# A change to a kernel

A Trainium2 kernel in Tile for eight cores. Each change is traced through the code before it is run; then its result is given, and at the end why.

## The inputs

From the reference program:

~~~python
D_MODEL = 1024
BATCH = 1
SEQ = 1024
DEPTH = 1
PLE_DIM = 256
HEAD_DIM = 64
DIFF_HEADS = 4
DIFF_QK = 2 * HEAD_DIM
DIFF_V = 2 * HEAD_DIM
DIFF_WIDTH = DIFF_HEADS * DIFF_V
DIL_HEADS = 8
DIL_WIDTH = DIL_HEADS * HEAD_DIM
DIL_PATTERNS = ((128, 1), (512, 4), (2048, 16))
MIX_WIDTH = DIFF_WIDTH + DIL_WIDTH
Q_BLOCK = 128
NORM_EPS = 1e-6
MASK_VALUE = -1e30
IN_SPLIT_SIZES = (
    DIFF_HEADS * DIFF_QK,
    DIFF_HEADS * DIFF_QK,
    DIFF_WIDTH,
    DIL_WIDTH,
    DIL_WIDTH,
    DIL_WIDTH,
    MIX_WIDTH,
)
IN_WIDTH = sum(IN_SPLIT_SIZES)
IN_SPLIT_IDX = tuple(int(v) for v in np.cumsum(IN_SPLIT_SIZES)[:-1])
kernel_name = "hymba_diff_dilated_alibi_ple_encoder"
_drawn_inputs = setup_float32
def setup_float32(seed: int = 0) -> dict:
    key = jax.random.key(0)
    ks = jax.random.split(key, 20)
    f32 = jnp.float32
    def gain(k, n):
        return 1.0 + 0.02 * jax.random.normal(k, (DEPTH, n), f32)
    return {
        "x": jax.random.normal(ks[0], (BATCH, SEQ, D_MODEL), f32),
        "p": jax.random.normal(ks[1], (DEPTH, BATCH, SEQ, PLE_DIM), f32),
        "mix_norm_g": gain(ks[2], D_MODEL),
        "w_in": jax.random.normal(ks[3], (DEPTH, D_MODEL, IN_WIDTH), f32) * D_MODEL ** -0.5,
        "diff_q_norm_g": gain(ks[4], HEAD_DIM),
        "diff_k_norm_g": gain(ks[5], HEAD_DIM),
        "lambda_q1": 0.1 * jax.random.normal(ks[6], (DEPTH, HEAD_DIM), f32),
        "lambda_k1": 0.1 * jax.random.normal(ks[7], (DEPTH, HEAD_DIM), f32),
        "lambda_q2": 0.1 * jax.random.normal(ks[8], (DEPTH, HEAD_DIM), f32),
        "lambda_k2": 0.1 * jax.random.normal(ks[9], (DEPTH, HEAD_DIM), f32),
        "diff_sub_norm_g": gain(ks[10], DIFF_V),
        "dil_q_norm_g": gain(ks[11], HEAD_DIM),
        "dil_k_norm_g": gain(ks[12], HEAD_DIM),
        "w_out": jax.random.normal(ks[13], (DEPTH, MIX_WIDTH, D_MODEL), f32) * MIX_WIDTH ** -0.5,
        "ple_norm_g": gain(ks[14], D_MODEL),
        "w_ple_gate": jax.random.normal(ks[15], (DEPTH, D_MODEL, D_MODEL), f32) * D_MODEL ** -0.5,
        "w_ple_proj": jax.random.normal(ks[16], (DEPTH, PLE_DIM, D_MODEL), f32) * PLE_DIM ** -0.5,
    }
def setup_float32(seed=0):
    import zlib
    import numpy as np
    out = dict(_drawn_inputs(seed))
    spreads = {}
    factors = {'mix_norm_g': 4.633,
     'diff_q_norm_g': 8.0,
     'diff_k_norm_g': 8.0,
     'lambda_q1': 7.445,
     'lambda_k2': 8.0,
     'diff_sub_norm_g': 24.464,
     'dil_q_norm_g': 8.0,
     'dil_k_norm_g': 8.0,
     'ple_norm_g': 200.0,
     'p': 3.675,
     'w_ple_gate': 5.254,
     'w_ple_proj': 3.681}
    for name, (base, spread) in spreads.items():
        noise = np.random.default_rng([zlib.crc32(name.encode()), seed]).standard_normal(out[name].shape)
        drawn = base * np.exp(spread * noise) if base else spread * noise
        out[name] = __import__('jax').numpy.asarray(drawn.astype(out[name].dtype))
    for name, factor in factors.items():
        out[name] = (out[name] * factor).astype(out[name].dtype)
    return out
def setup_inputs():
    return {k: jnp.asarray(v).astype(jnp.bfloat16) for k, v in setup_float32(0).items()}
~~~

## The kernel

This version passes the check below. Parts that the changes do not touch are left out, as marked.

~~~python
from contextlib import ExitStack
import numpy as np
from concourse import mybir
import concourse.bass as bass
from concourse.libnrt import PhysicalAddress
from concourse.replica_groups import get_dma_mask_from_physical, logical_to_physical_core_id
F32 = mybir.dt.float32
F16 = mybir.dt.float16
BF = mybir.dt.bfloat16
AF = mybir.ActivationFunctionType
ALU = mybir.AluOpType
AX = mybir.AxisListType
G = [list(range(8))]
EPS = 1e-6
NEG = -60000.0
NT = 1056
def input_shard_spec():
    return {"p": (None, None, ("core_a", "core_b", "hbm"), None)}
def _tables():
    p = np.arange(128)[:, None].astype(np.float64)
    tabs = np.zeros((8, 128, NT))
    for c in range(8):
        sd = 2.0 ** (-2.0 * (c // 2 + 1))
        sl = 2.0 ** (-(c + 1.0))
        tabs[c, :, 0:128] = -2 * sd * np.maximum(p - np.arange(128)[None], 0)
        d = p - (np.arange(256)[None] - 64)
        t1 = np.where(np.abs(d) <= 64, -sl * np.abs(d), NEG)
        tabs[c, :, 128:384] = t1
        tabs[c, :, 384:448] = NEG
        tabs[c, :, 448:512] = t1[:, 64:128]
        tabs[c, :, 512:576] = t1[:, 128:192]
        tabs[c, :, 576:640] = NEG
        d = p + 128 - np.arange(384)[None]
        near, same = np.abs(d) <= 64, d % 4 == 0
        tabs[c, :, 640:1024] = np.where(near | same, -sl * 4 * np.abs(d) + np.log(2.0) * (near & same), NEG)
        a = tabs[c, :, 1024:1056].reshape(128, 8, 4)
        pos = np.arange(8)[None] * 128 + p
        a[:, :, 0] = sd * pos
        a[:, :, 1] = 1
        a[:, :, 2] = 1
        a[:, :, 3] = -sd * pos
    return tabs[:, :, 0:1024].astype(np.float16), tabs[:, :, 1024:].astype(np.float16)
def kernel(tc, ins, outs):
    nc = tc.nc
    x, w_in, out = ins["x"], ins["w_in"], outs[0]
    ident_d = nc.inline_tensor(np.eye(128, dtype=np.float16), name="ident_c")
    identb_d = nc.inline_tensor(np.eye(128).astype(mybir.dt.np(BF)), name="identb_c")
    tab_np, aug_np = _tables()
    tab_d = nc.inline_tensor(tab_np, name="bias_c")
    aug_d = nc.inline_tensor(aug_np, name="aug_c")
    pida = nc.scalar.partition_id()
    PEQ = {mybir.EngineType.PE}
    TAILQ = {mybir.EngineType.PE, mybir.EngineType.Activation, mybir.EngineType.DVE}
    with (
        tc.sbuf_pool(name="cst", bufs=1) as cst,
        tc.sbuf_pool(name="wk", bufs=2) as wk,
        tc.sbuf_pool(name="st", bufs=4) as st,
        tc.tile_pool(name="dr", bufs=1, space=bass.MemoryType.DRAM) as dr,
        ExitStack() as es,
    ):
        ident = cst.tile([128, 128], F16, name="ident")
        identb = cst.tile([128, 128], BF, name="identb")
        gb = cst.tile([128, 4, 64], BF, name="gb")
        x_ns = [cst.tile([128, 2, 1024], BF, name="x_n%d" % c, tag="xe%d" % c) for c in range(4)]
        def x_nat(t):
            return x_ns[t // 2][:, t % 2, :]
        w_r = cst.tile([128, 8, 448], BF, name="w_r")
        wf = cst.tile([128, 8, 448], F16, name="wf")
        xT = cst.tile([128, 8, 1024], BF, name="xT")
        xTr = cst.tile([128, 8, 128], BF, name="xTr")
        xo = cst.tile([128, 1024], BF, name="xo")
        gm = cst.tile([128, 8], BF, name="gm")
        tabs = cst.tile([128, 1024], F16, name="tabs")
        aug = cst.tile([128, 8, 4], F16, name="aug")
        xv = x[0].rearrange("(t p) d -> p t d", p=128)
        wv = w_in[0].rearrange("(k p) n -> p k n", p=128)
        def load_xT(q, t):
            q.dma_start_transpose(out=xT[:, :, t * 128:t * 128 + 128], in_=x[0][t * 128:t * 128 + 128, :])
        def load_gb(q, i):
            n = ["diff_q_norm_g", "diff_k_norm_g", "dil_q_norm_g", "dil_k_norm_g"][i]
            q.dma_start(out=gb[:, i, :], in_=ins[n].broadcast_to([128, 64]))
        def load_w(g, off):
            a, b = CG[g]
            nc.scalar.dma_start(out=w_r[:, :, a:b], in_=wv[:, :, bass.ds(off, b - a)])
        CG = [(0, 64), (64, 128), (128, 192), (192, 256), (256, 320), (320, 448)]
        nc.sync.dma_start(out=gm[:], in_=ins["mix_norm_g"][0].rearrange("(k p) -> p k", p=128))
        load_xT(nc.sync, 0)
        for g, off in enumerate((0, 512, 1536, 2048)):
            load_w(g, pida * 64 + off)
        load_xT(nc.sync, 1)
        load_xT(nc.sync, 2)
        nc.sync.dma_start(out=ident[:], in_=ident_d[:])
        load_w(4, pida * 64 + 2560)
        load_xT(nc.sync, 3)
        load_w(5, (pida // 2) * 128 + 1024)
        warm = cst.tile([128, 2], F32, name="warm")
        nc.vector.memset(warm[:], 0.0)
        nc.scalar.activation(warm[:, 1:2], warm[:, 0:1], AF.Exp)
        pid = nc.sync.partition_id()
        nc.sync.dma_start(out=aug[:], in_=aug_d[bass.ds(pid, 1)].rearrange("o p (t a) -> p (o t) a", a=4))
        load_xT(nc.sync, 4)
        for t in range(5, 8):
            nc.sync.dma_start(out=x_nat(t - 1), in_=xv[:, t - 1, :])
            load_xT(nc.sync, t)
        nc.sync.dma_start_transpose(out=xTr[:], in_=x[0][bass.ds(pid * 128, 128), :])
        nc.sync.dma_start(out=x_nat(7), in_=xv[:, 7, :])
        nc.sync.dma_start(out=xo[:], in_=x[0][bass.ds(pid * 128, 128), :])
        nc.sync.dma_start(out=tabs[:], in_=tab_d[bass.ds(pid, 1)].rearrange("o p w -> p (o w)"))
        gp8 = cst.tile([8, 128], BF, name="gp8")
        gsub = cst.tile([128, 1], BF, name="gsub")
        lamv = cst.tile([128, 4, 64], BF, name="lamv")
        p_n = cst.tile([128, 256], BF, name="p_n")
        wp = cst.tile([128, 2, 1024], BF, name="wp")
        wz_r = cst.tile([128, 8, 1024], BF, name="wz_r")
        wg_r = cst.tile([128, 8, 1024], BF, name="wg_r")
        wo = cst.tile([128, 8, 1024], BF, name="wo")
        for h in (1, 0):
            nc.sync.dma_start(out=wz_r[:, :, 512 * h:512 * h + 512], in_=wv[:, :, 3072 + 512 * h:3584 + 512 * h])
        def late_loads():
            nc.sync.dma_start(out=identb[:], in_=identb_d[:])
            nc.sync.dma_start(out=p_n[:], in_=ins["p"][0, 0])
            nc.sync.dma_start(out=gp8[:], in_=ins["ple_norm_g"][0].rearrange("(k p) -> k p", p=128))
            nc.sync.dma_start(out=wp[:], in_=ins["w_ple_proj"][0].rearrange("(k p) n -> p k n", p=128))
            nc.sync.dma_start(out=gsub[:], in_=ins["diff_sub_norm_g"][0].rearrange("(p o) -> p o", o=1))
            for i, n in enumerate(["lambda_q1", "lambda_k1", "lambda_q2", "lambda_k2"]):
                nc.sync.dma_start(out=lamv[:, i, :], in_=ins[n].broadcast_to([128, 64]))
            nc.sync.dma_start(out=wo[:], in_=ins["w_out"][0].rearrange("(k p) n -> p k n", p=128))
            load_wg(0)
        def load_wg(h):
            ks = slice(4 * h, 4 * h + 4)
            nc.sync.dma_start(out=wg_r[:, ks, :], in_=ins["w_ple_gate"][0].rearrange("(k p) n -> p k n", p=128)[:, ks, :])
        gmf = cst.tile([128, 8], F32, name="gmf")
        mhalf = cst.tile([128, 8], F32, name="mhalf")
        nc.vector.memset(mhalf[:], -0.5)
        ep4 = cst.tile([128, 2], F32, name="ep4")
        nc.vector.memset(ep4[:], EPS / 2048)
        mone = cst.tile([128, 1], F32, name="mone")
        nc.vector.memset(mone[:], -1.0)
        sgn = cst.tile([128, 1], F32, name="sgn")
        nc.vector.memset(sgn[:], 1.0)
        nc.vector.memset(sgn[64:96, :], -1.0)
        grow = cst.tile([128, 2, 64], F32, name="grow")
        NAT = cst.tile([128, 32, 128], F16, name="NAT")
        nc.vector.memset(NAT[:, :, 64:128], 0.0)
        nc.gpsimd.memset(NAT[:, 1:32:4, 96:97], 1.0)
        nc.gpsimd.memset(NAT[:, 3:32:4, 64:128:32], 1.0)
        QKn = cst.tile([128, 4, 1152], F16, name="QKn")
        QD, KD, QL, K1 = QKn[:, 0, 64:1088], QKn[:, 1, 64:1088], QKn[:, 2, 64:1088], QKn[:, 3, :]
        KDm = cst.tile([128, 1024], F16, name="KDm")
        QKc = cst.tile([128, 2, 4, 2, 128], F16, name="QKc")
        Kc = QKc[:, 1]
        nc.gpsimd.memset(QKn[:, 3, 0:64], 0.0)
        nc.gpsimd.memset(QKn[:, 3, 1088:1152], 0.0)
        NMPs = []
        for i in range(3):
            nmp = cst.tile([128, 2, 128], F16, name="nmp%d" % i)
            nc.vector.memset(nmp[:], 0.0)
            NMPs.append(nmp)
        V = cst.tile([128, 8, 193], F16, name="V")
        nc.gpsimd.memset(V[:, :, 192:193], 1.0)
        vd = dr.tile([1024, 64], F16, name="vd")
        od = dr.tile([1024, 66], F32, name="od")
        V1 = cst.tile([128, 9, 65], F16, name="V1")
        Vc = cst.tile([128, 2, 4, 65], F16, name="Vc")
        nc.gpsimd.memset(V1[0:64, 0, :], 0.0)
        nc.gpsimd.memset(V1[64:128, 8, :], 0.0)
        nc.gpsimd.memset(V1[:, :, 64:65], 1.0)
        nc.gpsimd.memset(Vc[:, :, :, 64:65], 1.0)
        ssx = cst.tile([128, 8], F32, name="ssx")
        epx = cst.tile([128, 8], F32, name="epx")
        def rsq(dst, src, scale, n):
            tmp = st.tile([128, n], F32, name="rsq_t%d" % n)
            nc.gpsimd.tensor_scalar(tmp[:], src, scale, EPS, ALU.mult, ALU.add)
            return nc.gpsimd.tensor_tensor(dst, tmp[:], mhalf[:, 0:n], ALU.pow)
        last = {}
        def tok(t):
            return slice(t * 128, t * 128 + 128)
        dgs, vs = {}, {}
        us, sqs, s4s, t4s, r4s, pqs = {}, {}, {}, {}, {}, {}
        def w_gain(g):
            a, b = CG[g]
            n = 8 if g < 5 else 5
            nc.vector.tensor_tensor(wf[:, 0:n, a:b], w_r[:, 0:n, a:b], gm[:, 0:n].unsqueeze(2).broadcast_to([128, n, b - a]), ALU.mult)
            for k in range(n, 8):
                nc.scalar.mul(wf[:, k, a:b], w_r[:, k, a:b], gmf[:, k:k + 1])
        def x_square(t):
            junk = wk.tile([128, 1024], BF, name="junk")
            nc.scalar.activation(junk[:], x_nat(t), AF.Square, accum_out=ssx[:, t:t + 1])
        def x_gram(t):
            dgs[t] = pt.tile([128, 512], F32, name="ST")[:, 0:128]
            for k in range(8):
                nc.tensor.matmul(dgs[t], xT[:, k, tok(t)], xT[:, k, tok(t)], start=(k == 0), stop=(k == 7), skip_group_check=True)
        def x_diag(t):
            dj = wk.tile([128, 128], F32, name="dj")
            nc.vector.scalar_tensor_tensor(dj[:], dgs[t], 1.0, ident[:], ALU.mult, ALU.mult,
                                           accum_out=ssx[:, t:t + 1])
        def x_stats(t):
            t4s[t] = st.tile([128, 5], F32, name="t4")
            nc.vector.tensor_scalar(t4s[t][:, 4:5], ssx[:, t:t + 1], 1.0 / 1024, EPS, ALU.mult, ALU.add)
            nc.vector.tensor_scalar(epx[:, t:t + 1], ssx[:, t:t + 1], EPS / 1024, EPS * EPS, ALU.mult, ALU.add)
        def qkv(t, groups):
            if t not in us:
                us[t] = p1.tile([128, 512], F32, name="qk", bufs=3)
            for a, b in groups:
                if a >= 256 and t not in vs:
                    vs[t] = p1.tile([128, 512], F32, name="v") if t % 2 == 0 else pt.tile([128, 512], F32, name="ST")
                o = vs[t][:, a - 256:b - 256] if a >= 256 else us[t][:, a:b]
                for k in range(8):
                    nc.tensor.matmul(o, xT[:, k, tok(t)], wf[:, k, a:b], start=(k == 0 and a in (0, 256)),
                                     stop=(k == 7 and b in (256, 448)), skip_group_check=True)
        def qk_square(t):
            sqs[t] = wk.tile([128, 4, 64], F32, name="sq")
            nc.scalar.activation(sqs[t][:], us[t][:, 0:256].rearrange("p (g d) -> p g d", g=4), AF.Square)
        def qk_s4(t):
            s4s[t] = st.tile([128, 4], F32, name="s4")
            nc.vector.tensor_reduce(s4s[t][:], sqs[t][:], AX.X, ALU.add)
        def qk_rstd(t):
            nc.vector.tensor_scalar(t4s[t][:, 0:4], s4s[t][:], 1.0 / 64, epx[:, t:t + 1], ALU.mult, ALU.add)
            r4s[t] = st.tile([128, 5], F32, name="r4")
            last["pool"] = nc.gpsimd.tensor_tensor(r4s[t][:], t4s[t][:], mhalf[:, 0:5], ALU.pow)
        def qk_norm(t):
            uv = us[t][:, 0:256].rearrange("p (a b d) -> p a b d", a=2, b=2)
            nv = NAT[:, 4 * t:4 * t + 4, 0:64].rearrange("p (a b) d -> p a b d", a=2)
            r = r4s[t][:, 0:4].rearrange("p (a b) -> p a b", a=2)
            nc.vector.tensor_tensor(nv[:, :, 1, :], uv[:, :, 1, :], r[:, :, 1].unsqueeze(2).broadcast_to([128, 2, 64]), ALU.mult)
            for a in range(2):
                nc.vector.scalar_tensor_tensor(nv[:, a, 0, :], uv[:, a, 0, :], r[:, a, 0:1], grow[:, a, :], ALU.mult, ALU.mult)
# ... lines 228 to 237 left out
        def flip(t):
            pqs[t] = po.tile([128, 8, 128], F16, name="po")
            for g in range(4):
                nc.tensor.transpose(pqs[t][:, g, :], NAT[:, 4 * t + g, :], ident[:])
        def k_evac(t):
            h, j = t // 4, t % 4 * 32
            nc.vector.tensor_copy(QKc[:, :, :, h, j:j + 32], pqs[t][:, 2:4, :].rearrange("q a (j c) -> q a c j", c=4))
        def q_evac(t):
            nc.scalar.copy(QKn[:, :, 64 + t * 128:192 + t * 128], pqs[t][:, 0:4, :])
        send = cst.tile([128, 8, 128], F16, name="send")
        sendl = cst.tile([128, 8, 64], F16, name="sendl")
        NM = cst.tile([128, 8, 2], F32, name="NM")
        O1 = cst.tile([128, 8, 65], F32, name="O1")
        OX = cst.tile([128, 8, 66], F32, name="OX")
        RX = cst.tile([128, 8, 66], F32, name="RX")
# ... lines 253 to 255 left out
        def t1half(t, b):
            if t == 0 and b == 0:
                return tabs[:, 384:512]
            if t == 7 and b == 1:
                return tabs[:, 512:640]
            return T1[:, 128 * b:128 * b + 128]
        U = [("L", 0), ("L", 2), ("L", 4), ("L", 6)] + [("D", t) for t in range(8)]
        PTx = {}
        def mm(o, l, r, start, stop):
            nc.tensor.matmul(o, l, r, start=start, stop=stop, skip_group_check=True)
        def qcls(t):
            return QKc[:, 0, t % 4, t // 4, :]
        def s_nat(n):
            kind, t = U[n]
            nmp = NMPs[n % 3]
            if kind == "D":
                S = pb.tile([128, 1024], F32, name="S")
                kb = 128 * t
                for b0 in (0, 512):
                    l1 = min(max(kb, b0), b0 + 512)
                    dg = b0 <= kb < b0 + 512
                    if l1 > b0:
                        mm(S[:, b0:l1], QD[:, tok(t)], KDm[:, b0:l1], True, l1 == b0 + 512)
                    if l1 < b0 + 512:
                        mm(S[:, l1:b0 + 512], QD[:, tok(t)], KD[:, l1:b0 + 512], l1 == b0, not dg)
                        if dg:
                            mm(S[:, kb:kb + 128], ident[:], T0, False, True)
                last["red"] = nc.vector.tensor_reduce(nmp[:, 0, 96:97], S[:], AX.X, ALU.max, negate=True)
            else:
                S = pb.tile([128, 4, 256], F32, name="S")
                for i in range(2):
                    q = t + i
                    a, b = 2 * i, 2 * i + 1
                    cls, h = q % 4, q // 4
                    if q in (0, 7):
                        mm(S[:, a, 0:128], ident[:], t1half(q, 0), True, False)
                        mm(S[:, a, 128:256], ident[:], t1half(q, 1), False, False)
                    else:
                        mm(S[:, a, :], ident[:], T1, True, False)
                    mm(S[:, b, :], ident[:], T23[:, 128 * (1 - h):128 * (1 - h) + 256], False, False)
                    mm(S[:, a, :], QL[:, tok(q)], K1[:, 128 * q:128 * q + 256], False, False)
                    mm(S[:, b, :], qcls(q), Kc[:, cls, :, :].rearrange("q h j -> q (h j)"), False, True)
                nc.vector.tensor_reduce(nmp[:, :, 64:128:32], S[:].rearrange("p (i a) k -> p i a k", i=2), AX.X, ALU.max, negate=True)
        def m_row(n):
            kind, t = U[n]
            nmp = NMPs[n % 3]
            M = po.tile([128, 512], F32, name="po")
# ... lines 303 to 312 left out
        def s_tr(n):
            kind, t = U[n]
            PT = wk.tile([128, 8, 128], F16, name="PT")
            PTx[n] = PT
            for i in range(2):
                ST = pt.tile([128, 4, 128], F32, name="ST")
# ... lines 319 to 335 left out
        def av(n):
            kind, t = U[n]
            PT = PTx[n]
            O = po.tile([128, 512], F32, name="po")
            if kind == "D":
                for k in range(8):
                    nc.tensor.matmul(O[:, 0:129], PT[:, k, :], V[:, k, 64:193], start=(k == 0), stop=(k == 7))
                if t >= 4:
                    r = st.tile([128, 1], F32, name="rl")
                    nc.vector.reciprocal(r[:], O[:, 128:129])
                    nc.scalar.mul(send[:, t, :], O[:, 0:128], r[:])
                else:
                    Oc = wk.tile([128, 129], F32, name="Oc")
                    nc.scalar.copy(Oc[:], O[:, 0:129])
                    r = st.tile([128, 1], F32, name="rl")
                    nc.gpsimd.tensor_tensor(r[:], Oc[:, 128:129], mone[:], ALU.pow)
                    nc.gpsimd.tensor_scalar(send[:, t, :], Oc[:, 0:128], r[:], None, ALU.mult)
            else:
                for i in range(2):
                    q = t + i
                    cls = q % 4
                    oa, ob_ = O[:, 130 * i:130 * i + 65], O[:, 130 * i + 65:130 * i + 130]
                    mm(oa, PT[:, 4 * i, :], V1[:, q, :], i == 0, False)
                    mm(oa, PT[:, 4 * i + 1, :], V1[:, q + 1, :], False, False)
                    mm(ob_, PT[:, 4 * i + 2, :], Vc[:, 0, cls, :], False, False)
                    mm(ob_, PT[:, 4 * i + 3, :], Vc[:, 1, cls, :], False, i == 1)
                Ov = O[:, 0:260].rearrange("p (i a d) -> p i a d", i=2, a=2)
                nc.vector.tensor_copy(O1[:, t:t + 2, :], Ov[:, :, 0, :])
                nc.scalar.copy(OX[:, t:t + 2, 0:65], Ov[:, :, 1, :])
                if t == 6:
                    nc.vector.tensor_copy(OX[:, :, 65:66], NM[:, :, 1:2])
                    nc.sync.dma_start(out=od[:].rearrange("(h p c) d -> p h c d", h=2, c=4),
                                      in_=OX[:].rearrange("p (h c) d -> p h c d", h=2))
                    back = nc.sync.dma_start(out=RX[:], in_=od[:].rearrange("(t p) d -> p t d", p=128))
                    with tc.issue_after(back.ins):
                        load_wg(1)
        def merge():
            mm_ = st.tile([128, 8], F32, name="mm_")
            nc.vector.tensor_tensor(mm_[:], NM[:, :, 0], RX[:, :, 65], ALU.min)
            da = st.tile([128, 2, 8], F32, name="da")
            nc.vector.tensor_tensor(da[:, 0, :], mm_[:], NM[:, :, 0], ALU.subtract)
            nc.vector.tensor_tensor(da[:, 1, :], mm_[:], RX[:, :, 65], ALU.subtract)
            ea = st.tile([128, 2, 8], F32, name="ea")
            nc.scalar.activation(ea[:], da[:], AF.Exp)
            dl = st.tile([128, 2, 8], F32, name="dl")
            nc.vector.tensor_tensor(dl[:, 0, :], ea[:, 0, :], O1[:, :, 64], ALU.mult)
            nc.vector.tensor_tensor(dl[:, 1, :], ea[:, 1, :], RX[:, :, 64], ALU.mult)
            de = st.tile([128, 8], F32, name="de")
            nc.vector.tensor_tensor(de[:], dl[:, 0, :], dl[:, 1, :], ALU.add)
            rd = st.tile([128, 8], F32, name="rd")
            nc.vector.reciprocal(rd[:], de[:])
            cc_ = st.tile([128, 2, 8], F32, name="cc_")
            nc.vector.tensor_tensor(cc_[:], ea[:], rd[:].unsqueeze(1).broadcast_to([128, 2, 8]), ALU.mult)
            t1 = wk.tile([128, 8, 64], F32, name="t1", bufs=1)
            nc.gpsimd.tensor_tensor(t1[:], O1[:, :, 0:64], cc_[:, 0, :].unsqueeze(2).broadcast_to([128, 8, 64]), ALU.mult)
            t2 = wk.tile([128, 8, 64], F32, name="t2", bufs=1)
            nc.vector.tensor_tensor(t2[:], RX[:, :, 0:64], cc_[:, 1, :].unsqueeze(2).broadcast_to([128, 8, 64]), ALU.mult)
            nc.vector.tensor_tensor(sendl[:], t1[:], t2[:], ALU.add)
        sz = cst.tile([128, 1024], F16, name="sz")
        hp = cst.tile([128, 1024], F16, name="hp")
        rown = cst.tile([128, 2], F32, name="rown")
        xTo = cst.tile([128, 8, 128], F16, name="xTo")
        sso = cst.tile([128, 1], F32, name="sso")
        def own_prep():
            junk = wk.tile([128, 1024], BF, name="junk")
            nc.scalar.activation(junk[:], xo[:], AF.Square, accum_out=sso[:])
            rsq(rown[:, 0:1], sso[:], 1.0 / 1024, 1)
            nc.gpsimd.tensor_scalar(rown[:, 1:2], rown[:, 0:1], 0.5, None, ALU.mult)
        Zs = {}
        th = cst.tile([128, 1024], F16, name="th")
        zc = cst.tile([128, 1024], F16, name="zc")
        gpf = cst.tile([128, 8], F32, name="gpf")
        pTs = cst.tile([128, 2, 128], BF, name="pTs")
        def own_z_mm(h, ks=range(8)):
            hs = slice(h * 512, h * 512 + 512)
            if h not in Zs:
                Zs[h] = pt.tile([128, 512], F32, name="ST")
            for k in ks:
                nc.tensor.matmul(Zs[h][:], xTo[:, k, :], wz_r[:, k, hs], start=(k == 0), stop=(k == 7))
        def own_z_act(h):
            hs = slice(h * 512, h * 512 + 512)
            nc.scalar.activation(th[:, hs], Zs[h][:], AF.Tanh, scale=rown[:, 1:2])
            if h:
                nc.vector.tensor_scalar(zc[:, hs], Zs[h][:], rown[:, 0:1], None, ALU.mult)
            else:
                nc.scalar.mul(zc[:, hs], Zs[h][:], rown[:, 0:1])
        def own_z_gate(h):
            hs = slice(h * 512, h * 512 + 512)
            nc.gpsimd.tensor_scalar(th[:, hs], th[:, hs], 1.0, None, ALU.add)
            nc.gpsimd.tensor_tensor(sz[:, hs], th[:, hs], zc[:, hs], ALU.mult)
        def own_p():
            pp_t = po.tile([128, 8, 128], BF, name="po")
            for k in range(2):
                nc.tensor.transpose(pp_t[:, k, :], p_n[:, k * 128:(k + 1) * 128], identb[:])
            nc.tensor.transpose(pp_t[:, 2, 0:8], gp8[:], identb[0:8, 0:8])
            nc.vector.tensor_copy(pTs[:], pp_t[:, 0:2, :])
            nc.vector.tensor_scalar(gpf[:], pp_t[:, 2, 0:8], 1.0 / 64, None, ALU.mult)
        PPs = {}
        def own_pp(h, pool, name):
            hs = slice(h * 512, h * 512 + 512)
            PPs[h] = pool.tile([128, 512], F32, name=name)
            for k in range(2):
                nc.tensor.matmul(PPs[h][:], pTs[:, k, :], wp[:, k, hs], start=(k == 0), stop=(k == 1))
        def own_pp_evac(h):
            nc.scalar.mul(hp[:, h * 512:h * 512 + 512], PPs[h][:], 0.5)
        recl = cst.tile([128, 8, 64], F16, name="recl")
        pt = es.enter_context(tc.psum_pool(name="pt", bufs=2))
        po = es.enter_context(tc.psum_pool(name="po", bufs=2))
        p1s = ExitStack()
        p1 = p1s.enter_context(tc.psum_pool(name="p1", bufs=1))
        ALLQ = {mybir.EngineType.PE, mybir.EngineType.Activation, mybir.EngineType.DVE, mybir.EngineType.Pool}
        with tc.manual_schedule(engines=ALLQ):
            def front(i):
                qk_square(i)
                qk_s4(i)
                x_stats(i)
                qk_rstd(i)
# ... lines 453 to 474 left out
            nc.vector.tensor_tensor(grow[:], gb[:, 0:4:2, :], gb[:, 1:4:2, :], ALU.mult)
            nc.vector.tensor_scalar(grow[:], grow[:], 0.125, None, ALU.mult)
            nc.vector.tensor_copy(NAT[:, 0:32:4, 64:66], aug[:, :, 0:2])
            nc.vector.tensor_copy(NAT[:, 1:32:4, 64:66], aug[:, :, 2:4])
            qk_norm(0)
            w_gain(5)
# ... lines 481 to 487 left out
            for i in range(3, 10):
# ... lines 489 to 492 left out
                if i == 9:
                    own_z_mm(1)
                v_evac(i - 2 if i > 3 else 0)
                if i == 3:
                    v_evac(1)
                if i >= 4:
                    for t in [0, 1] if i == 4 else [i - 3]:
                        q_evac(t)
                        k_evac(t)
                for t in [0, 1] if i == 3 else [i - 2]:
                    flip(t)
                if i < 8:
# ... lines 505 to 507 left out
                if i in (5, 6):
                    ks = slice(4 * i - 20, 4 * i - 16)
                    nc.gpsimd.tensor_tensor(xTo[:, ks, :], xTr[:, ks, :], gm[:, ks].unsqueeze(2).broadcast_to([128, 4, 128]), ALU.mult)
                if i == 7:
                    own_prep()
                if i < 7:
                    x_square(i + 1)
            own_z_mm(0, range(4))
            q_evac(7)
            k_evac(7)
            own_z_act(1)
            nc.gpsimd.tensor_scalar(KDm[:], KD, sgn[:], None, ALU.mult)
        tc.no_sync_barrier()
        tc.hold_ready_signals(G, last["pool"].ins)
        late_loads()
        p1s.close()
        pb = es.enter_context(tc.psum_pool(name="pb", bufs=2))
        with tc.manual_schedule(engines=PEQ):
            s_nat(0)
            s_nat(1)
# ... lines 528 to 530 left out
            for n in range(12):
# ... lines 532 to 538 left out
                if n == 4:
                    with tc.issue_after(last["nm"].ins):
                        own_z_gate(1)
                        own_z_gate(0)
                if n == 6:
                    merge()
                if n == 10:
                    own_p()
            av(11)
        gsc = cst.tile([128, 1], F32, name="gsc")
        lp = cst.tile([128, 2, 64], F32, name="lp")
        ls = cst.tile([128, 2], F32, name="ls")
        le = cst.tile([128, 2], F32, name="le")
        nlam = cst.tile([128, 1], F32, name="nlam")
        with tc.issue_after(last["pool"].ins):
            nc.gpsimd.tensor_scalar(gsc[:], gsub[:], 0.4, None, ALU.mult)
            nc.gpsimd.tensor_tensor(lp[:], lamv[:, 0:4:2, :], lamv[:, 1:4:2, :], ALU.mult)
            nc.vector.tensor_reduce(ls[:], lp[:], AX.X, ALU.add)
            nc.scalar.activation(le[:], ls[:], AF.Exp)
            nc.gpsimd.tensor_tensor(nlam[:], le[:, 1:2], le[:, 0:1], ALU.subtract)
            nc.gpsimd.tensor_scalar(nlam[:], nlam[:], -0.2, None, ALU.add)
        rec = cst.tile([128, 8, 128], F16, name="rec")
        with tc.issue_after(last["pool"].ins):
            with tc.collective(replica_groups=G, shared_outs=[recl[:]], sems=1) as cc:
                (rs_,) = cc.sems
                inc = cc.remote_dma_broadcast_einops(recl[:], sendl[:], remote_sem=rs_, rearrange="R p S t -> S p R t")
                cc.wait_inc(rs_, inc, acquire=[recl[:]])
            with tc.collective(replica_groups=G, shared_outs=[rec[:]], sems=1) as cc:
                (rs_,) = cc.sems
                inc = cc.remote_dma_broadcast_einops(rec[:], send[:], remote_sem=rs_, rearrange="R p S t -> S p R t")
                cc.wait_inc(rs_, inc, acquire=[rec[:]])
        with tc.manual_schedule(engines=TAILQ):
            CS = [slice(256 * c, 256 * c + 256) for c in range(4)]
            y = cst.tile([128, 1024], F16, name="y")
            yT = cst.tile([128, 8, 128], F16, name="yT")
            nc.vector.tensor_tensor(y[:, 512:1024].rearrange("p (h d) -> p h d", h=8), recl[:],
                                    sz[:, 512:1024].rearrange("p (h d) -> p h d", h=8), ALU.mult)
            for h in range(2):
                own_pp(h, pt, "ST")
                own_pp_evac(h)
            ypb = pt.tile([128, 8, 128], F16, name="ST")
            for k in (4, 5, 6, 7):
                nc.tensor.transpose(ypb[:, k, :], y[:, k * 128:(k + 1) * 128], ident[:])
            nc.scalar.mul(yT[:, 4:8, :], ypb[:, 4:8, :], 0.5)
            X2 = [(pb if c % 2 == 0 else po).tile([128, 512], F32, name="S" if c % 2 == 0 else "po") for c in range(4)]
            for c in range(4):
                nc.tensor.matmul(X2[c][:, 0:256], identb[:], xo[:, CS[c]], start=True, stop=False)
            for c in range(4):
                for k in (4, 5, 6, 7):
                    nc.tensor.matmul(X2[c][:, 0:256], yT[:, k, :], wo[:, k, CS[c]], start=False, stop=False)
            ad = cst.tile([128, 4, 128], F32, name="ad")
            sa = st.tile([128, 4], F32, name="sa")
            sb = st.tile([128, 4], F32, name="sb")
            ra = st.tile([128, 4], F32, name="ra")
            aj = wk.tile([128, 4, 128], F32, name="aj", bufs=1)
            ya = cst.tile([128, 4, 128], F32, name="ya")
            for i in (0, 2):
                nc.vector.scalar_tensor_tensor(ad[:, i:i + 2, :], rec[:, 2 * i + 1:2 * i + 4:2, :], nlam[:],
                                               rec[:, 2 * i:2 * i + 4:2, :], ALU.mult, ALU.add)
            for h in (0, 1):
                nc.scalar.activation(aj[:, h, :], ad[:, h, :], AF.Square, accum_out=sa[:, h:h + 1])
            for h in (2, 3):
                nc.vector.scalar_tensor_tensor(aj[:, h, :], ad[:, h, :], 1.0, ad[:, h, :], ALU.mult, ALU.mult,
                                               accum_out=sa[:, h:h + 1])
            for i in (2, 0):
                nc.vector.tensor_scalar(sb[:, i:i + 2], sa[:, i:i + 2], 1.0 / 128, EPS, ALU.mult, ALU.add)
                nc.gpsimd.tensor_tensor(ra[:, i:i + 2], sb[:, i:i + 2], mhalf[:, 0:2], ALU.pow)
            for i in (2, 0):
                nc.vector.tensor_tensor(ya[:, i:i + 2, :].rearrange("p h d -> p (h d)"),
                                        ad[:, i:i + 2, :].rearrange("p h d -> p (h d)"), sz[:, 128 * i:128 * i + 256], ALU.mult)
            yps = {}
            for i in (2, 0):
                yps[i] = pt.tile([128, 8, 128], F16, name="ST")
                nc.vector.tensor_scalar(y[:, i * 128:i * 128 + 128], ya[:, i, :], ra[:, i:i + 1], None, ALU.mult)
                nc.scalar.mul(y[:, i * 128 + 128:i * 128 + 256], ya[:, i + 1, :], ra[:, i + 1:i + 2])
                for k in (i, i + 1):
                    nc.tensor.transpose(yps[i][:, k, :], y[:, k * 128:(k + 1) * 128], ident[:])
            for i in (2, 0):
                nc.vector.tensor_scalar(yT[:, i:i + 2, :], yps[i][:, i:i + 2, :], gsc[:], None, ALU.mult)
            x2 = cst.tile([128, 1024], F16, name="x2")
            s2 = st.tile([128, 2], F32, name="s2")
            xj = wk.tile([128, 1024], BF, name="junk")
            x2T = cst.tile([128, 8, 128], F16, name="x2T")
            def x2_mm(c, ks):
                for k in ks:
                    nc.tensor.matmul(X2[c][:, 0:256], yT[:, k, :], wo[:, k, CS[c]], start=False, stop=(k == 1))
            def x2_evac(c):
                if c % 2 == 0:
                    nc.vector.tensor_copy(x2[:, CS[c]], X2[c][:, 0:256])
                else:
                    nc.scalar.copy(x2[:, CS[c]], X2[c][:, 0:256])
            def x2_sq(h):
                hs = slice(512 * h, 512 * h + 512)
                nc.scalar.activation(xj[:, hs], x2[:, hs], AF.Square, accum_out=s2[:, h:h + 1])
            xps = {}
            def x2_tr(c, evac):
                if not evac:
                    xps[c] = pt.tile([128, 8, 128], F16, name="ST")
                    for k in range(2):
                        nc.tensor.transpose(xps[c][:, k, :], x2[:, c * 256 + k * 128:c * 256 + (k + 1) * 128], ident[:])
                else:
                    nc.vector.tensor_tensor(x2T[:, 2 * c:2 * c + 2, :], xps[c][:, 0:2, :],
                                            gpf[:, 2 * c:2 * c + 2].unsqueeze(2).broadcast_to([128, 2, 128]), ALU.mult)
            x2_mm(0, (2, 3))
            x2_mm(1, (2, 3))
            x2_mm(0, (0, 1))
            x2_mm(1, (0, 1))
            x2_mm(2, (2, 3, 0, 1))
            NCH = 4
            W = 1024 // NCH
            Gs = {}
            def gate_mm(c, j):
                if c not in Gs:
                    Gs[c] = (pb if c % 2 == 0 else po).tile([128, 512], F32, name="S" if c % 2 == 0 else "po")
                for k in (2 * j, 2 * j + 1):
                    nc.tensor.matmul(Gs[c][:, 0:W], x2T[:, k, :], wg_r[:, k, CS[c]], start=(k == 0), stop=(k == 7))
            x2_evac(0)
            x2_evac(1)
            x2_tr(0, False)
            x2_mm(3, (2, 3, 0, 1))
            x2_sq(0)
            x2_evac(2)
            x2_evac(3)
            x2_sq(1)
            x2_tr(0, True)
            for c in range(1, 4):
                x2_tr(c, False)
                x2_tr(c, True)
            for j in range(4):
                gate_mm(0, j)
            s2j = st.tile([128, 2], F32, name="s2j")
            s2t = st.tile([128, 1], F32, name="s2t")
            nc.vector.scalar_tensor_tensor(s2j[:], s2[:], 1.0 / 1024 / 1024, ep4[:], ALU.mult, ALU.add, accum_out=s2t[:])
            r2s = st.tile([128, 1], F32, name="r2s")
            nc.gpsimd.tensor_tensor(r2s[:], s2t[:], mhalf[:, 0:1], ALU.pow)
            ev = [cst.tile([128, 8, W], BF, name="ev%d" % c, tag="xe%d" % c) for c in range(NCH)]
            hx = cst.tile([128, 1024], F16, name="hx")
            for c in range(4):
                nc.vector.tensor_tensor(hx[:, CS[c]], hp[:, CS[c]], x2[:, CS[c]], ALU.add)
            obs = []
            for c in range(NCH):
                cs = CS[c]
                if c > 0:
                    for j in range(4):
                        gate_mm(c, j)
                tg = wk.tile([128, W], F16, name="tg")
                nc.scalar.activation(tg[:], Gs[c][:, 0:W], AF.Tanh, scale=r2s[:])
                og = wk.tile([128, W], F16, name="og")
                nc.vector.tensor_tensor(og[:], tg[:], hp[:, cs], ALU.mult)
                ob = cst.tile([128, W], BF, name="ob%d" % c)
                nc.vector.tensor_tensor(ob[:], og[:], hx[:, cs], ALU.add)
                obs.append(ob)
        with tc.collective(replica_groups=G, shared_outs=[e[:] for e in ev], sems=NCH, alternate_barrier_sems=True) as cc:
            for arm in tc.SwitchCoreId(engines=[mybir.EngineType.Pool], n=128):
                me, rank = int(arm) % 128, arm.logical % 8
                base = arm.logical - rank
                root = logical_to_physical_core_id(base)
                if rank == 0:
# ... lines 697 to 699 left out
                    for c in range(NCH):
                        cc.wait_inc(cc.sems[c], total, acquire=[ev[c][:]])
                else:
                    to = PhysicalAddress.from_phys(root)
                    for c in range(NCH):
                        cc.remote_dma(ev[c][:, rank, :], obs[c][:], remote_sem=cc.sems[c], pid=to.pnc,
                                      routing_id=to.rid, dma_engine_mask=get_dma_mask_from_physical(me, root))
        with tc.If(pid == 0):
            def own_out(c):
                nc.sync.dma_start(out=out[0][0:128, c * W:c * W + W], in_=obs[c][:])
# ... lines 710 to 716 left out
~~~

## The check

Each version is built for the chip and then run in the instruction-level simulator with its race detector on. The run must end, and the outputs must be finite and agree with the reference within bounds. A version can fail by a data race, a semaphore race, a deadlock, NaN or inf, wrong values, a read of memory that it has not written, or a refusal by the build. The simulator fills memory that was never written with NaN and refuses most reads of bytes that still belong to an earlier tile. Tile gives a tile its slot at its first write; tiles of one tag take their slots in the order in which the code first writes them, while other ready work may be reordered; a deadlock over slots is found when the kernel is built. The race detector takes semaphore waits and drains, with what follows from them, as order. Queue order serves between TensorE's matmuls and transposes, except in the row-tile case below; on another engine it does not order a compute instruction's write after an earlier compute instruction's read, whatever the distance. It also counts as data races, when nothing orders them, two engines on one PSUM bank and 32-partition quadrant, reads included; two matmuls from different row tiles of one tiling mode into one bank and quadrant; and two Pool instructions in which different Q7 cores both read or both write the same 16 partitions, the cores being counted from each operand's start partition. A wait on an engine's compute instruction covers its earlier compute instructions. Most reads of SBUF or PSUM bytes last written under another tensor's name are refused, padding included.

## Change 1, to the kernel above

~~~diff
--- before.py
+++ after.py
@@ -13,7 +13,7 @@
 G = [list(range(8))]
 EPS = 1e-6
 NEG = -60000.0
-NT = 1056
+NT = 1057
 def input_shard_spec():
     return {"p": (None, None, ("core_a", "core_b", "hbm"), None)}
 def _tables():
@@ -39,6 +39,7 @@
         a[:, :, 1] = 1
         a[:, :, 2] = 1
         a[:, :, 3] = -sd * pos
+        tabs[c, :, 1056] = c % 2
     return tabs[:, :, 0:1024].astype(np.float16), tabs[:, :, 1024:].astype(np.float16)
 def kernel(tc, ins, outs):
     nc = tc.nc
@@ -71,7 +72,8 @@
         xo = cst.tile([128, 1024], BF, name="xo")
         gm = cst.tile([128, 8], BF, name="gm")
         tabs = cst.tile([128, 1024], F16, name="tabs")
-        aug = cst.tile([128, 8, 4], F16, name="aug")
+        augp = cst.tile([128, 33], F16, name="aug")
+        aug = augp[:, 0:32].rearrange("p (t a) -> p t a", a=4)
         xv = x[0].rearrange("(t p) d -> p t d", p=128)
         wv = w_in[0].rearrange("(k p) n -> p k n", p=128)
         def load_xT(q, t):
@@ -97,7 +99,7 @@
         nc.vector.memset(warm[:], 0.0)
         nc.scalar.activation(warm[:, 1:2], warm[:, 0:1], AF.Exp)
         pid = nc.sync.partition_id()
-        nc.sync.dma_start(out=aug[:], in_=aug_d[bass.ds(pid, 1)].rearrange("o p (t a) -> p (o t) a", a=4))
+        nc.sync.dma_start(out=augp[:], in_=aug_d[bass.ds(pid, 1)].rearrange("o p a -> p (o a)"))
         load_xT(nc.sync, 4)
         for t in range(5, 8):
             nc.sync.dma_start(out=x_nat(t - 1), in_=xv[:, t - 1, :])
@@ -116,14 +118,14 @@
         wo = cst.tile([128, 8, 1024], BF, name="wo")
         for h in (1, 0):
             nc.sync.dma_start(out=wz_r[:, :, 512 * h:512 * h + 512], in_=wv[:, :, 3072 + 512 * h:3584 + 512 * h])
+        for i, n in enumerate(["lambda_q1", "lambda_k1", "lambda_q2", "lambda_k2"]):
+            nc.sync.dma_start(out=lamv[:, i, :], in_=ins[n].broadcast_to([128, 64]))
         def late_loads():
             nc.sync.dma_start(out=identb[:], in_=identb_d[:])
             nc.sync.dma_start(out=p_n[:], in_=ins["p"][0, 0])
             nc.sync.dma_start(out=gp8[:], in_=ins["ple_norm_g"][0].rearrange("(k p) -> k p", p=128))
             nc.sync.dma_start(out=wp[:], in_=ins["w_ple_proj"][0].rearrange("(k p) n -> p k n", p=128))
             nc.sync.dma_start(out=gsub[:], in_=ins["diff_sub_norm_g"][0].rearrange("(p o) -> p o", o=1))
-            for i, n in enumerate(["lambda_q1", "lambda_k1", "lambda_q2", "lambda_k2"]):
-                nc.sync.dma_start(out=lamv[:, i, :], in_=ins[n].broadcast_to([128, 64]))
             nc.sync.dma_start(out=wo[:], in_=ins["w_out"][0].rearrange("(k p) n -> p k n", p=128))
             load_wg(0)
         def load_wg(h):
@@ -160,6 +162,11 @@
         nc.gpsimd.memset(V[:, :, 192:193], 1.0)
         vd = dr.tile([1024, 64], F16, name="vd")
         od = dr.tile([1024, 66], F32, name="od")
+        lp = cst.tile([128, 2, 64], F32, name="lp")
+        ls = cst.tile([128, 2], F32, name="ls")
+        le = cst.tile([128, 2], F32, name="le")
+        nlam = cst.tile([128, 1], F32, name="nlam")
+        csel = cst.tile([128, 1], F32, name="csel")
         V1 = cst.tile([128, 9, 65], F16, name="V1")
         Vc = cst.tile([128, 2, 4, 65], F16, name="Vc")
         nc.gpsimd.memset(V1[0:64, 0, :], 0.0)
@@ -510,6 +517,11 @@
                     nc.gpsimd.tensor_tensor(xTo[:, ks, :], xTr[:, ks, :], gm[:, ks].unsqueeze(2).broadcast_to([128, 4, 128]), ALU.mult)
                 if i == 7:
                     own_prep()
+                    nc.gpsimd.tensor_tensor(lp[:], lamv[:, 0:4:2, :], lamv[:, 1:4:2, :], ALU.mult)
+                if i == 8:
+                    nc.vector.tensor_reduce(ls[:], lp[:], AX.X, ALU.add)
+                if i == 9:
+                    nc.scalar.activation(le[:], ls[:], AF.Exp)
                 if i < 7:
                     x_square(i + 1)
             own_z_mm(0, range(4))
@@ -517,11 +529,16 @@
             k_evac(7)
             own_z_act(1)
             nc.gpsimd.tensor_scalar(KDm[:], KD, sgn[:], None, ALU.mult)
+            nc.gpsimd.tensor_tensor(nlam[:], le[:, 1:2], le[:, 0:1], ALU.subtract)
+            nc.gpsimd.tensor_scalar(nlam[:], nlam[:], -1.2, augp[:, 32:33], ALU.add, ALU.mult)
+            nc.gpsimd.tensor_scalar(csel[:], nlam[:], 1.0, None, ALU.add)
+            nc.gpsimd.tensor_scalar(V[:, :, 64:192], V[:, :, 64:192], csel[:], None, ALU.mult)
         tc.no_sync_barrier()
         tc.hold_ready_signals(G, last["pool"].ins)
         late_loads()
         p1s.close()
-        pb = es.enter_context(tc.psum_pool(name="pb", bufs=2))
+        pbs = ExitStack()
+        pb = pbs.enter_context(tc.psum_pool(name="pb", bufs=2))
         with tc.manual_schedule(engines=PEQ):
             s_nat(0)
             s_nat(1)
@@ -545,18 +562,11 @@
                 if n == 10:
                     own_p()
             av(11)
+        pbs.close()
+        tp = es.enter_context(tc.psum_pool(name="tp", bufs=4))
         gsc = cst.tile([128, 1], F32, name="gsc")
-        lp = cst.tile([128, 2, 64], F32, name="lp")
-        ls = cst.tile([128, 2], F32, name="ls")
-        le = cst.tile([128, 2], F32, name="le")
-        nlam = cst.tile([128, 1], F32, name="nlam")
         with tc.issue_after(last["pool"].ins):
-            nc.gpsimd.tensor_scalar(gsc[:], gsub[:], 0.4, None, ALU.mult)
-            nc.gpsimd.tensor_tensor(lp[:], lamv[:, 0:4:2, :], lamv[:, 1:4:2, :], ALU.mult)
-            nc.vector.tensor_reduce(ls[:], lp[:], AX.X, ALU.add)
-            nc.scalar.activation(le[:], ls[:], AF.Exp)
-            nc.gpsimd.tensor_tensor(nlam[:], le[:, 1:2], le[:, 0:1], ALU.subtract)
-            nc.gpsimd.tensor_scalar(nlam[:], nlam[:], -0.2, None, ALU.add)
+            nc.gpsimd.tensor_scalar(gsc[:], gsub[:], 0.4 * 128 ** 0.5, None, ALU.mult)
         rec = cst.tile([128, 8, 128], F16, name="rec")
         with tc.issue_after(last["pool"].ins):
             with tc.collective(replica_groups=G, shared_outs=[recl[:]], sems=1) as cc:
@@ -576,54 +586,49 @@
             for h in range(2):
                 own_pp(h, pt, "ST")
                 own_pp_evac(h)
-            ypb = pt.tile([128, 8, 128], F16, name="ST")
+            ypb = po.tile([128, 8, 128], F16, name="po")
             for k in (4, 5, 6, 7):
                 nc.tensor.transpose(ypb[:, k, :], y[:, k * 128:(k + 1) * 128], ident[:])
             nc.scalar.mul(yT[:, 4:8, :], ypb[:, 4:8, :], 0.5)
-            X2 = [(pb if c % 2 == 0 else po).tile([128, 512], F32, name="S" if c % 2 == 0 else "po") for c in range(4)]
+            X2 = [tp.tile([128, 512], F32, name="tp") for c in range(4)]
+            def x2_mm(c, ks):
+                for k in ks:
+                    mm(X2[c][:, 0:256], yT[:, k, :], wo[:, k, CS[c]], False, k == 1)
             for c in range(4):
-                nc.tensor.matmul(X2[c][:, 0:256], identb[:], xo[:, CS[c]], start=True, stop=False)
+                mm(X2[c][:, 0:256], identb[:], xo[:, CS[c]], True, False)
             for c in range(4):
-                for k in (4, 5, 6, 7):
-                    nc.tensor.matmul(X2[c][:, 0:256], yT[:, k, :], wo[:, k, CS[c]], start=False, stop=False)
-            ad = cst.tile([128, 4, 128], F32, name="ad")
+                x2_mm(c, (4, 5, 6, 7))
+            ad = cst.tile([128, 4, 128], F16, name="ad")
             sa = st.tile([128, 4], F32, name="sa")
-            sb = st.tile([128, 4], F32, name="sb")
             ra = st.tile([128, 4], F32, name="ra")
             aj = wk.tile([128, 4, 128], F32, name="aj", bufs=1)
-            ya = cst.tile([128, 4, 128], F32, name="ya")
-            for i in (0, 2):
-                nc.vector.scalar_tensor_tensor(ad[:, i:i + 2, :], rec[:, 2 * i + 1:2 * i + 4:2, :], nlam[:],
-                                               rec[:, 2 * i:2 * i + 4:2, :], ALU.mult, ALU.add)
-            for h in (0, 1):
-                nc.scalar.activation(aj[:, h, :], ad[:, h, :], AF.Square, accum_out=sa[:, h:h + 1])
-            for h in (2, 3):
-                nc.vector.scalar_tensor_tensor(aj[:, h, :], ad[:, h, :], 1.0, ad[:, h, :], ALU.mult, ALU.mult,
-                                               accum_out=sa[:, h:h + 1])
+            ya = cst.tile([128, 4, 128], F16, name="ya")
             for i in (2, 0):
-                nc.vector.tensor_scalar(sb[:, i:i + 2], sa[:, i:i + 2], 1.0 / 128, EPS, ALU.mult, ALU.add)
-                nc.gpsimd.tensor_tensor(ra[:, i:i + 2], sb[:, i:i + 2], mhalf[:, 0:2], ALU.pow)
+                nc.vector.tensor_tensor(ad[:, i:i + 2, :], rec[:, 2 * i:2 * i + 4:2, :], rec[:, 2 * i + 1:2 * i + 4:2, :], ALU.add)
+            for i in (2, 0):
+                nc.scalar.activation(aj[:, i, :], ad[:, i, :], AF.Square, accum_out=sa[:, i:i + 1])
+                nc.vector.scalar_tensor_tensor(aj[:, i + 1, :], ad[:, i + 1, :], 1.0, ad[:, i + 1, :], ALU.mult, ALU.mult,
+                                               accum_out=sa[:, i + 1:i + 2])
+                nc.gpsimd.scalar_tensor_tensor(ra[:, i:i + 2], sa[:, i:i + 2], 128 * EPS, mhalf[:, 0:2], ALU.add, ALU.pow)
             for i in (2, 0):
                 nc.vector.tensor_tensor(ya[:, i:i + 2, :].rearrange("p h d -> p (h d)"),
                                         ad[:, i:i + 2, :].rearrange("p h d -> p (h d)"), sz[:, 128 * i:128 * i + 256], ALU.mult)
-            yps = {}
             for i in (2, 0):
-                yps[i] = pt.tile([128, 8, 128], F16, name="ST")
+                yps = pt.tile([128, 8, 128], F16, name="ST")
                 nc.vector.tensor_scalar(y[:, i * 128:i * 128 + 128], ya[:, i, :], ra[:, i:i + 1], None, ALU.mult)
                 nc.scalar.mul(y[:, i * 128 + 128:i * 128 + 256], ya[:, i + 1, :], ra[:, i + 1:i + 2])
                 for k in (i, i + 1):
-                    nc.tensor.transpose(yps[i][:, k, :], y[:, k * 128:(k + 1) * 128], ident[:])
-            for i in (2, 0):
-                nc.vector.tensor_scalar(yT[:, i:i + 2, :], yps[i][:, i:i + 2, :], gsc[:], None, ALU.mult)
+                    nc.tensor.transpose(yps[:, k, :], y[:, k * 128:(k + 1) * 128], ident[:])
+                nc.vector.tensor_scalar(yT[:, i:i + 2, :], yps[:, i:i + 2, :], gsc[:], None, ALU.mult)
+                if i:
+                    for c in range(4):
+                        x2_mm(c, (2, 3))
             x2 = cst.tile([128, 1024], F16, name="x2")
             s2 = st.tile([128, 2], F32, name="s2")
             xj = wk.tile([128, 1024], BF, name="junk")
             x2T = cst.tile([128, 8, 128], F16, name="x2T")
-            def x2_mm(c, ks):
-                for k in ks:
-                    nc.tensor.matmul(X2[c][:, 0:256], yT[:, k, :], wo[:, k, CS[c]], start=False, stop=(k == 1))
             def x2_evac(c):
-                if c % 2 == 0:
+                if c != 1:
                     nc.vector.tensor_copy(x2[:, CS[c]], X2[c][:, 0:256])
                 else:
                     nc.scalar.copy(x2[:, CS[c]], X2[c][:, 0:256])
@@ -631,44 +636,44 @@
                 hs = slice(512 * h, 512 * h + 512)
                 nc.scalar.activation(xj[:, hs], x2[:, hs], AF.Square, accum_out=s2[:, h:h + 1])
             xps = {}
-            def x2_tr(c, evac):
-                if not evac:
-                    xps[c] = pt.tile([128, 8, 128], F16, name="ST")
-                    for k in range(2):
-                        nc.tensor.transpose(xps[c][:, k, :], x2[:, c * 256 + k * 128:c * 256 + (k + 1) * 128], ident[:])
-                else:
+            def x2_tr(c):
+                xps[c] = (po if c < 2 else pt).tile([128, 8, 128], F16, name="po" if c < 2 else "ST")
+                for k in range(2):
+                    nc.tensor.transpose(xps[c][:, k, :], x2[:, c * 256 + k * 128:c * 256 + (k + 1) * 128], ident[:])
+            def x2T_evac(c):
+                if c < 3:
                     nc.vector.tensor_tensor(x2T[:, 2 * c:2 * c + 2, :], xps[c][:, 0:2, :],
                                             gpf[:, 2 * c:2 * c + 2].unsqueeze(2).broadcast_to([128, 2, 128]), ALU.mult)
-            x2_mm(0, (2, 3))
-            x2_mm(1, (2, 3))
-            x2_mm(0, (0, 1))
-            x2_mm(1, (0, 1))
-            x2_mm(2, (2, 3, 0, 1))
+                else:
+                    for k in range(2):
+                        nc.scalar.mul(x2T[:, 2 * c + k, :], xps[c][:, k, :], gpf[:, 2 * c + k:2 * c + k + 1])
+            for c in range(4):
+                x2_mm(c, (0, 1))
+                x2_evac(c)
+                if c == 1:
+                    x2_sq(0)
+                if c > 1:
+                    x2_tr(c - 2)
+            x2_sq(1)
             NCH = 4
             W = 1024 // NCH
             Gs = {}
             def gate_mm(c, j):
                 if c not in Gs:
-                    Gs[c] = (pb if c % 2 == 0 else po).tile([128, 512], F32, name="S" if c % 2 == 0 else "po")
+                    Gs[c] = tp.tile([128, 512], F32, name="tp")
                 for k in (2 * j, 2 * j + 1):
                     nc.tensor.matmul(Gs[c][:, 0:W], x2T[:, k, :], wg_r[:, k, CS[c]], start=(k == 0), stop=(k == 7))
-            x2_evac(0)
-            x2_evac(1)
-            x2_tr(0, False)
-            x2_mm(3, (2, 3, 0, 1))
-            x2_sq(0)
-            x2_evac(2)
-            x2_evac(3)
-            x2_sq(1)
-            x2_tr(0, True)
-            for c in range(1, 4):
-                x2_tr(c, False)
-                x2_tr(c, True)
-            for j in range(4):
-                gate_mm(0, j)
+            x2T_evac(0)
+            x2T_evac(1)
+            x2_tr(2)
+            x2_tr(3)
             s2j = st.tile([128, 2], F32, name="s2j")
             s2t = st.tile([128, 1], F32, name="s2t")
             nc.vector.scalar_tensor_tensor(s2j[:], s2[:], 1.0 / 1024 / 1024, ep4[:], ALU.mult, ALU.add, accum_out=s2t[:])
+            x2T_evac(2)
+            x2T_evac(3)
+            for j in range(4):
+                gate_mm(0, j)
             r2s = st.tile([128, 1], F32, name="r2s")
             nc.gpsimd.tensor_tensor(r2s[:], s2t[:], mhalf[:, 0:1], ALU.pow)
             ev = [cst.tile([128, 8, W], BF, name="ev%d" % c, tag="xe%d" % c) for c in range(NCH)]
~~~

### Trace

**1. Inventory, in diff order.**
- `NT` becomes 1057; table column 1056 holds `c % 2`.
- `augp` [128, 33] F16 replaces the tile; `aug` is a view of columns 0:32; one DMA fills 33 columns.
- The `lamv` loads move from `late_loads` to just after the `wz_r` loads.
- `lp`, `ls`, `le`, `nlam` are allocated earlier; `csel` is new.
- At trips i = 7, 8, 9: Pool product, DVE reduce, ACT Exp.
- After `KDm`: Pool forms `nlam` and `csel`, then scales `V[:, :, 64:192]` in place.
- `pb` moves to its own stack and closes; `tp` (4 bufs) opens.
- `gsc` gains `128 ** 0.5`; the old lambda block goes.
- Tail: `ypb` to `po`, `X2` and `Gs` to `tp`, F16 `ad`/`ya`, one Pool op for `ra`, reordered x2 work, `xps` split between `po` and `pt`.

**2. Table shapes.** `a = tabs[c, :, 1024:1056].reshape(128, 8, 4)` still takes 32 columns, and column 1056 exists in width 1057. The second return slice `1024:` has 33 columns, so the source viewed as `"o p a -> p (o a)"` is [128, 33], equal to `augp[:]`. `aug[:, :, 0:2]` is [128, 8, 2], as its NAT destination needs. The scalar column starts at byte 64, element-aligned. Closed.

**3. Who writes `lamv` before the early read?** The tile is created before the `wz_r` loop; the four DMAs write all of `lamv[:, i, :]`, i = 0..3, from the sync queue before `tensor_tensor(lp[:], lamv[:, 0:4:2, :], ...)` in program order. They precede `late_loads` and wait on no compute result. Tile adds the completion wait. Closed.

**4. Can the new chain deadlock in the manual schedule?** `range(3, 10)` reaches 7, 8 and 9. Trip 7: Pool runs `own_prep`'s ops (fed by ACT's `sso` of the same trip), then `lp`. Trip 8: DVE reads `lp`. Trip 9: ACT reads `ls`. After the loop: ACT `q_evac(7)`, Pool `KDm`, then Pool reads `le`. Every edge among these points forward in program order. Parts of the loop body are left out, so their interleaving is not judged. No cycle in the printed lines.

**5. Is the folded lambda right?** The old value was L = le1 - le0 - 0.2, applied to odd `rec` rows. Now `nlam` = (le1 - le0 - 1.2) * parity and `csel` = that + 1. Even core: 0 + 1 = 1. Odd core: L. `V` column 192, the denominator's ones, lies outside 64:192, so `send` becomes L * O / den on odd cores. `ad` adds rows 0, 2 with 1, 3 for i = 0, and rows 4, 6 with 5, 7 for i = 2. The same formula results.

**6. Does scaling V disturb another reader or writer?** `av` reads `V[:, k, 64:193]` later, on PE, and Tile records that read after write. The L units read `V1` and `Vc`. The lines that evacuate V and fill V1 and Vc are partly left out, but they precede the scaling in code order and are tracked. The Pool chain nlam, csel, V keeps all operands starting at partition 0, so each Q7 core works on its own 16 partitions. Different cores do not meet there.

**7. Is the scalar operand legal?** `augp[:, 32:33]` is an F16 pointer scalar beside immediate -1.2. The Trainium skill (scalar operands page) lets a Vector instruction convert a pointer scalar of its own dtype, with an fp32 immediate whatever the other scalar's dtype. For Pool the Trainium skill does not say; this stays as a residual build risk. `csel` is F32, like `sgn` in the neighbouring Pool op. `gpsimd.scalar_tensor_tensor` has only SBUF operands; Pool already computes `ALU.pow` in `tensor_tensor`, but the combined form is new, so it is a second small risk.

**8. Norm algebra and range.** (sa + 128 EPS)^-0.5 equals (sa/128 + EPS)^-0.5 / sqrt(128), and `gsc` restores sqrt(128). `sa` is F32. `ad` is of order tens and `sz` of order tens, so `ya` in F16 stays around thousands at most, below 65504. `y` shrinks by 11.3, and `yT` returns to its former scale. The accumulator outputs remain F32, so the narrower `ad` does not narrow the sums.

**9. PSUM budget.** `pt` 2 + `po` 2 + `p1` (3 qk + 1 v) = 8 banks. After `p1s.close()`: 2 + 2 + `pb` 2 x 2 = 8. After `pbs.close()`: 2 + 2 + `tp` 4 x 1 = 8. `pb` is the newest pool when it closes, so closing is last-in first-out. All printed `pb` uses come before; `X2` and `Gs` now name `tp`. The first X2 writes must follow the last S reads, an order that comes from Tile's release of the old tiles.

**10. Slots by hand.** `tp`: X2[0..3] fill four slots. Gs[0] takes X2[0]'s after `x2_evac(0)`, and Gs[3] takes X2[3]'s after `x2_evac(3)`; all evacuations precede `gate_mm(0, 0)`. `po`: own_p, O of av(10), O of av(11), ypb, xps[0], xps[1]. xps[0] follows O's readers, and xps[1] follows the ACT mul of ypb. `pt`: two PPs, yps for i = 2, yps for i = 0, xps[2], xps[3]; each predecessor's reader is issued before it. No slot waits on a later instruction.

**11. Tail engine order.** i = 2: DVE and ACT write y 2, 3; PE transposes; DVE writes yT[2:4]; PE runs `x2_mm(c, (2, 3))`. i = 0 repeats without the matmuls, and `x2_mm(c, (0, 1))` follows. At c = 2 PE transposes chunk 0, already evacuated; at c = 3 chunk 1; chunks 2 and 3 follow. DVE's `s2j` waits for ACT's `x2_sq(1)`, which needs chunks 2 and 3 evacuated earlier on DVE. ACT's `x2T_evac(3)` needs `x2_tr(3)`, which does not wait for it. No cycle.

**12. Accumulation groups.** Each X2[c] has its own bank. The identity matmul starts it, then k = 4..7, 2, 3, 0, 1 add, and k = 1 stops. All eight k contribute exactly once. Each Gs[c] starts afresh with k = 0. By the PSUM page's rule, a start's clearing reaches only its own bank and quadrants, so groups do not disturb each other.

**13. Weighing.** SBUF growth is a few small columns while `ad` and `ya` halve, so no sum is needed. The riskiest new access is the in-place scaling of `V[:, :, 64:192]`; it closes on Tile's tracked order to `av` and on column 192 being spared. What remains is builder acceptance of the F16 Pool scalar, of the Pool `scalar_tensor_tensor`, and of the pool exchange. The forecast is a pass.

Verdict before the run: it passes the check (chance of passing: 80 in 100).

### Result

The version was refused by the build.

~~~text
ValueError: I-1320: Engine Pool is invalid for TensorScalarPtr instruction. Must be DVE. A scalar_tensor_tensor runs only on the Vector engine (DVE), and the compiler refuses the program. Use nc.vector.scalar_tensor_tensor
~~~

## Trying a fix

The message says that a `scalar_tensor_tensor` builds only on DVE. The tail loop `for i in (2, 0)` issues `nc.gpsimd.scalar_tensor_tensor(ra[:, i:i + 2], sa[:, i:i + 2], 128 * EPS, mhalf[:, 0:2], ALU.add, ALU.pow)`, which is on Pool. The change set this off by merging the former DVE scale-and-add into the Pool power. Step 7 called the combined form only a small risk. All other printed `scalar_tensor_tensor` calls use `nc.vector`. A repair can supply (sa + 128 * EPS) ** -0.5 from instructions that Pool accepts. Splitting it into a Pool `tensor_scalar` and a Pool `tensor_tensor`, as `rsq` does, keeps the work off DVE and relies on no untested DVE power.

~~~diff
--- before.py
+++ after.py
@@ -601,4 +601,5 @@
             ad = cst.tile([128, 4, 128], F16, name="ad")
             sa = st.tile([128, 4], F32, name="sa")
+            sb = st.tile([128, 4], F32, name="sb")
             ra = st.tile([128, 4], F32, name="ra")
             aj = wk.tile([128, 4, 128], F32, name="aj", bufs=1)
@@ -610,5 +611,6 @@
                 nc.vector.scalar_tensor_tensor(aj[:, i + 1, :], ad[:, i + 1, :], 1.0, ad[:, i + 1, :], ALU.mult, ALU.mult,
                                                accum_out=sa[:, i + 1:i + 2])
-                nc.gpsimd.scalar_tensor_tensor(ra[:, i:i + 2], sa[:, i:i + 2], 128 * EPS, mhalf[:, 0:2], ALU.add, ALU.pow)
+                nc.gpsimd.tensor_scalar(sb[:, i:i + 2], sa[:, i:i + 2], 128 * EPS, None, ALU.add)
+                nc.gpsimd.tensor_tensor(ra[:, i:i + 2], sb[:, i:i + 2], mhalf[:, 0:2], ALU.pow)
             for i in (2, 0):
                 nc.vector.tensor_tensor(ya[:, i:i + 2, :].rearrange("p h d -> p (h d)"),
~~~

Both new Pool forms already appear in the passing kernel, and their operands are F32 and start at partition 0. The `sb` tile adds only a small [128, 4] tag to `st`, and Tile orders the add before the power. The refusal may have hidden another one, chiefly the F16 pointer scalar `augp[:, 32:33]` in a Pool `tensor_scalar`, or a race around the pool exchange. These remain less likely than a pass. Chance of passing: 79 in 100.

The patched version passed the check.

The pass confirms that the build accepts the split Pool form, the F16 scalar `augp[:, 32:33]` and the `tp` pool, and that the outputs agree with the reference; the patched version was not run on a chip. The patch cures the fault for the check. It gives up only the fusion: each pass of the loop has one Pool instruction more and `sb` returns, while the `128 * EPS` algebra stays. No other printed place needs mending.

## Why change 1 failed

The rule that decides the case comes from the build's message: a `scalar_tensor_tensor` exists for the Vector engine alone. The opcode and its engine settle it; operands, dtypes and partitions play no part, and the refusal comes before any simulation. Before the change the lines were protected because DVE formed `sb` with a `tensor_scalar`, and Pool ran only a `tensor_tensor` with `ALU.pow`.

On a chip. The build refuses this version, so no program exists and nothing reaches a chip.

The trace in hindsight. Step 7 went wrong. It named the right instruction, "Pool already computes `ALU.pow` in `tensor_tensor`, but the combined form is new", then let it stand as "a second small risk". SBUF operands and an ALU operation known on Pool do not make the fused instruction available there. In the starting kernel every printed `scalar_tensor_tensor` is on `nc.vector`, and `rsq` splits its arithmetic and its power into two Pool instructions. That pattern pointed at the refusal, though only the engine rule settles it.

The F16 pointer scalar, the other doubt of step 7, stands unchanged in the patched version, which the build accepted. Step 13 listed the fused instruction again and still forecast a pass. The run of the patched version showed no second fault.

To carry over. When a change fuses two operations into one instruction, check that the engine named has that instruction: a scalar_tensor_tensor builds only on `nc.vector`, even where Pool runs the separate `tensor_scalar` and `tensor_tensor`.
